# A change to a kernel

A Trainium2 kernel in Tile for eight cores. Each change is traced through the code before it is run; then its result is given, and at the end why.

## The inputs

From the reference program:

~~~python
D_MODEL = 1024
BATCH = 1
SEQ = 256
DEPTH = 1
D_A = D_MODEL // 2
GMLP_GROUPS = 4
GMLP_CHUNK = 128
D_B = D_MODEL // 2
CONV_WIDTH = 31
HEAD_DIM = 64
N_HEADS = D_MODEL // 128
D_C = N_HEADS * HEAD_DIM
MOBA_BLOCK = 256
MOBA_TOPK = 3
Q_CHUNK = 128
N_BRANCH = 3
D_BRANCH = 512
W_IN_COLS = 3 * D_A + 3 * D_B + 4 * D_C + N_BRANCH * D_MODEL
ALPHA = (2 * DEPTH) ** 0.25
BETA = (8 * DEPTH) ** -0.25
LN_EPS = 1e-5
kernel_name = "hybrid_gmlp_conformer_moba_deepnorm"
_first_inputs = setup_float32
_narrow_inputs = setup_float32
~~~

The reference program's inputs, by name, type and shape, before any split over the cores:

~~~text
x: bfloat16 [1, 256, 1024]
w_in: bfloat16 [1, 1024, 8192]
sg_w: bfloat16 [1, 4, 128, 128]
sg_b: bfloat16 [1, 4, 128]
v_ln_g: bfloat16 [1, 512]
v_ln_b: bfloat16 [1, 512]
conv_w: bfloat16 [1, 31, 512]
conv_b: bfloat16 [1, 512]
cv_ln_g: bfloat16 [1, 512]
cv_ln_b: bfloat16 [1, 512]
w_branch: bfloat16 [1, 3, 512, 1024]
w_out: bfloat16 [1, 1024, 1024]
ln_g: bfloat16 [1, 1024]
ln_b: bfloat16 [1, 1024]
~~~

## The kernel

This version passes the check below.

~~~python
import numpy as np
from concourse import mybir, bass
DT = mybir.dt.bfloat16
F32 = mybir.dt.float32
ALU = mybir.AluOpType
ACTF = mybir.ActivationFunctionType
ALL = ("core_a", "core_b", "hbm")
def input_shard_spec():
    return {
        "sg_w": (None, ("core_a", "core_b"), None, None),
        "sg_b": (None, ("core_a", "core_b"), None),
        "v_ln_g": (None, ALL),
        "v_ln_b": (None, ALL),
        "conv_w": (None, None, ALL),
        "conv_b": (None, ALL),
        "cv_ln_g": (None, ALL),
        "cv_ln_b": (None, ALL),
    }
def kernel(tc, ins, outs):
    with tc.manual_schedule():
        body(tc, ins, outs)
def body(tc, ins, outs):
    nc = tc.nc
    V, S, G, P = nc.vector, nc.scalar, nc.gpsimd, nc.tensor
    alpha = 2.0 ** 0.25
    x, out = ins["x"][0], outs[0][0]
    w_in, w_br, w_out = ins["w_in"][0], ins["w_branch"][0], ins["w_out"][0]
    slopes = 2.0 ** -np.arange(1, 9)
    krow_d = nc.inline_tensor((8.0 * slopes[:, None] * np.arange(256)[None, :]).astype(np.float32), name="alibi_rows")
    with tc.sbuf_pool(name="sb", bufs=1) as sb, tc.psum_pool(name="ps", bufs=1) as ps:
        def T(shape, name, dt=DT):
            return sb.tile(shape, dt, name=name)
        def PS(shape, name, dt=F32, tag="sm"):
            return ps.tile(shape, dt, name=name, tag=tag, bufs=(4 if tag == "sm" else 2))
        xs = T([128, 2, 1024], "xs")
        xT = T([128, 8, 256], "xT")
        w0 = T([128, 8, 512], "w0")
        wB = T([128, 8, 2, 64], "wB")
        wU = T([128, 8, 2, 64], "wU")
        wG = T([128, 8, 2, 64], "wG")
        wM = T([128, 8, 2, 64], "wM")
        wb = T([128, 3, 4, 2, 64], "wb")
        wo = T([128, 1024], "wo")
        xr = T([128, 256], "xr")
        krow32 = T([1, 256], "krow32", F32)
        krow = T([1, 256], "krow")
        sgw = T([128, 128], "sgw")
        sgb = T([1, 128], "sgb")
        vb_row = T([1, 64], "vb_row")
        cb_row = T([1, 64], "cb_row")
        colb = T([64, 3], "colb")
        cwt = T([32, 64], "cwt")
        lng = T([128, 256], "lng")
        lnb = T([128, 256], "lnb")
        ident = T([128, 128], "ident")
        maskd = T([128, 128], "maskd")
        fold = T([128, 64], "fold")
        f16 = T([128, 2, 32], "f16")
        ones = T([1, 128], "ones")
        onesc = T([128, 1], "onesc")
        gm = T([128, 128], "gm", F32)
        nhalf = T([128, 2], "nhalf", F32)
        epst = T([128, 1], "epst", F32)
        Gt = T([128, 288], "Gt")
        warm = T([128, 512], "warm")
        junk = T([128, 1], "junk", F32)
        xv = x.rearrange("(t p) d -> p t d", p=128)
        for h in range(2):
            S.dma_start(out=xs[:, :, 512 * h:512 * h + 512], in_=xv[:, :, 512 * h:512 * h + 512])
        V.memset(warm[:], 0.0)
        V.memset(ident[:], 1.0)
        G.affine_select(out=ident[:], in_=ident[:], compare_op=ALU.is_equal, fill=0.0, base=0,
                        pattern=[[-1, 128]], channel_multiplier=1)
        V.memset(cwt[:], 0.0)
        V.memset(junk[:], 0.0)
        S.activation(out=junk[:], in_=junk[:], func=ACTF.Tanh)
        G.dma_start(out=cwt[0:31, :], in_=ins["conv_w"][0])
        G.dma_start(out=sgw[:], in_=ins["sg_w"][0, 0])
        G.dma_start(out=sgb[:], in_=ins["sg_b"][0])
        G.dma_start(out=vb_row[:], in_=ins["v_ln_b"][:, :])
        G.dma_start(out=cb_row[:], in_=ins["conv_b"][:, :])
        for i, nm in enumerate(["v_ln_g", "cv_ln_g", "cv_ln_b"]):
            G.dma_start(out=colb[:, i:i + 1], in_=ins[nm][0].unsqueeze(1))
        pid = nc.sync.partition_id()
        wr = w_in.rearrange("(kc p) c -> p kc c", p=128)
        wty = w_in.rearrange("(kc p) (ty c) -> p kc ty c", p=128, ty=16)
        col0 = pid * 512 + 6 * 512
        for a, b in ((0, 2), (2, 4), (4, 8)):
            nc.sync.dma_start(out=w0[:, a:b, :], in_=wr[:, a:b, bass.ds(col0, 512)])
        def direct(dst, tys):
            for i, ty in enumerate(tys):
                nc.sync.dma_start(out=dst[:, :, i, :], in_=wr[:, :, bass.ds(pid * 64 + 512 * ty, 64)])
        direct(wB, (3, 4))
        direct(wU, (1, 0))
        nc.sync.dma_start(out=krow32[:], in_=krow_d[bass.ds(pid, 1), :])
        direct(wG, (2, 5))
        direct(wM, (14, 15))
        for n in (2, 0, 1):
            wbn = w_br[n].rearrange("(q j) c -> q j c", j=4)
            for hh in range(2):
                nc.sync.dma_start(out=wb[:, n, :, hh, :], in_=wbn[:, :, bass.ds(pid * 64 + 512 * hh, 64)])
        for hh in range(2):
            nc.sync.dma_start(out=wo[64 * hh:64 * hh + 64, :], in_=w_out[bass.ds(pid * 64 + 512 * hh, 64), :])
        nc.sync.dma_start(out=xr[:],
                          in_=x[bass.ds(pid * 32, 32), :].rearrange("t (j f) -> j t f", j=4))
        for t_, nm in ((lng, "ln_g"), (lnb, "ln_b")):
            nc.sync.dma_start(out=t_[:],
                              in_=ins[nm][0].rearrange("(j f) -> j f", j=4).unsqueeze(1).to_broadcast([4, 32, 256]))
        V.memset(ones[:], 1.0)
        V.memset(onesc[:], 1.0)
        V.memset(Gt[:], 0.0)
        V.memset(maskd[:], 0.0)
        V.memset(nhalf[:], -0.5)
        V.memset(epst[:], 4e-5)
        V.memset(f16[:], 0.0)
        G.affine_select(out=maskd[:], in_=maskd[:], compare_op=ALU.is_ge, fill=-1e30, base=0,
                        pattern=[[-1, 128]], channel_multiplier=1)
        V.tensor_tensor(out=fold[:], in0=ident[:, 0:64], in1=ident[:, 64:128], op=ALU.add)
        wps = PS([128, 512], "wps")
        for i in range(7):
            P.matmul(out=wps[:], lhsT=warm[:, 0:128], rhs=warm[:], start=True, stop=True)
        for h in range(2):
            pt = PS([128, 4, 256], "xtp", DT)
            for kc in range(4):
                for t in range(2):
                    P.transpose(out=pt[:, kc, 128 * t:128 * t + 128],
                                in_=xs[:, t, 128 * (4 * h + kc):128 * (4 * h + kc) + 128], identity=ident[:])
            V.tensor_copy(out=xT[:, 4 * h:4 * h + 2, :], in_=pt[:, 0:2, :])
            S.copy(out=xT[:, 4 * h + 2:4 * h + 4, :], in_=pt[:, 2:4, :])
        Dm = T([128, 16, 64], "Dm")
        wTc = T([128, 16], "wTc")
        cwp = PS([64, 32], "cwp", DT)
        P.transpose(out=cwp[:], in_=cwt[:], identity=ident[0:32, 0:32])
        cwv = cwp[:].rearrange("p (m two) -> p two m", two=2)
        for k in range(2):
            V.tensor_scalar(out=wTc[64 * k:64 * k + 64, :], in0=cwv[:, k, :], scalar1=0.5, scalar2=None, op0=ALU.mult)
        G.affine_select(out=sgw[:], in_=sgw[:], compare_op=ALU.is_ge, fill=0.0, base=0,
                        pattern=[[-1, 128]], channel_multiplier=1)
        G.tensor_tensor(out=Dm[:], in0=fold[:].unsqueeze(1).to_broadcast([128, 16, 64]),
                        in1=wTc[:].unsqueeze(2).to_broadcast([128, 16, 64]), op=ALU.mult)
        hsb = T([128, 4, 256], "hsb")
        rc = T([64, 8, 256], "rc")
        st_a, st_b = T([128, 12], "st_a", F32), T([128, 12], "st_b", F32)
        sr_a, sr_b = T([128, 8, 12], "sr_a", F32), T([128, 8, 12], "sr_b", F32)
        ybr = [T([64, 256], f"ybr{n}") for n in range(3)]
        ev = [T([128, 4, 256], f"ev{n}") for n in range(3)]
        mixed = T([128, 256], "mixed")
        prt = T([128, 4, 512], "prt")
        rp = T([128, 4, 512], "rp")
        fin = T([128, 256], "fin")
        fa = T([128, 8, 256], "fa")
        q_, k_, cv_, cg_ = [rc[:, i, :] for i in range(4)]
        outs_sh = [rc[:], sr_a[:], sr_b[:], ev[0][:], ev[1][:], ev[2][:], rp[:], fa[:]]
        with tc.collective(replica_groups=[list(range(8))], shared_outs=outs_sh, sems=11) as cc:
            sem = list(cc.sems)
            def snd(i, dst, src, kw):
                inc = cc.remote_dma_broadcast_einops(dst, src, remote_sem=sem[i], **kw)
                return lambda: cc.wait_inc(sem[i], inc, acquire=[dst])
            AG = dict(repeat="R p f -> S p R f")
            E2 = dict(repeat="R (p j) t -> S (R p) j t", sizes={"p": 16})
            acc = PS([128, 4, 256], "acc", F32, "acc")
            for kc in range(8):
                for g in range(4):
                    P.matmul(out=acc[:, g, :], lhsT=w0[:, kc, g:512:4], rhs=xT[:, kc, :],
                             start=(kc == 0 and g % 2 == 0), stop=(kc == 7), skip_group_check=True)
            V.tensor_copy(out=hsb[:, 0:2, :], in_=acc[:, 0:2, :])
            S.copy(out=hsb[:, 2:4, :], in_=acc[:, 2:4, :])
            w_rc = snd(0, rc[:], hsb[:], dict(rearrange="R (S i) g t -> S (i g) R t", sizes={"i": 16}))
            def dmm(w, name):
                o = PS([128, 256], name)
                for kc in range(8):
                    P.matmul(out=o[:], lhsT=w[:, kc, :, :].rearrange("p a b -> p (a b)"), rhs=xT[:, kc, :],
                             start=(kc == 0), stop=(kc == 7))
                return o
            bp = dmm(wB, "bp")
            thb = T([64, 256], "thb")
            S.activation(out=thb[:], in_=bp[64:128, :], func=ACTF.Tanh, scale=0.5)
            V.scalar_tensor_tensor(out=Gt[0:64, 30:286], in0=thb[:], scalar=1.0, in1=bp[0:64, :], op0=ALU.add, op1=ALU.mult)
            V.tensor_copy(out=Gt[64:128, 29:285], in_=Gt[0:64, 30:286])
            up = dmm(wU, "up")
            vsb, usb = T([64, 256], "vsb"), T([64, 256], "usb")
            S.copy(out=vsb[:], in_=up[0:64, :])
            S.copy(out=usb[:], in_=up[64:128, :])
            cps = PS([128, 2, 64], "cps")
            for t in range(2):
                P.matmul(out=cps[:, t, :], lhsT=ones[:], rhs=cb_row[:], start=(t == 0), stop=False, skip_group_check=True)
            for t in range(2):
                for m in range(16):
                    o = 128 * t + 2 * m
                    P.matmul(out=cps[:, t, :], lhsT=Gt[:, o:o + 128], rhs=Dm[:, m, :],
                             start=False, stop=(m == 15), skip_group_check=True)
            for t in range(2):
                V.bn_stats(out=st_b[:, 6 * t:6 * t + 6], in_=cps[:, t, :])
            w_sb = snd(1, sr_b[:], st_b[:], AG)
            vtp = PS([128, 2, 64], "vtp", DT)
            for t in range(2):
                P.transpose(out=vtp[:, t, :], in_=vsb[:, 128 * t:128 * t + 128], identity=ident[0:64, 0:64])
            vt = T([128, 2, 64], "vt")
            V.tensor_copy(out=vt[:], in_=vtp[:])
            for t in range(2):
                V.bn_stats(out=st_a[:, 6 * t:6 * t + 6], in_=vt[:, t, :])
            w_sa = snd(2, sr_a[:], st_a[:], AG)
            V.tensor_copy(out=krow[:], in_=krow32[:])
            w_rc()
            lg = PS([128, 384], "lg")
            mk = dict(skip_group_check=True, stop=False)
            P.matmul(out=lg[:, 0:128], lhsT=ident[:], rhs=maskd[:], start=True, **mk)
            P.matmul(out=lg[:, 256:384], lhsT=ident[:], rhs=maskd[:], start=False, **mk)
            P.matmul(out=lg[:, 0:128], lhsT=ones[:], rhs=krow[:, 0:128], start=False, **mk)
            P.matmul(out=lg[:, 128:384], lhsT=ones[:], rhs=krow[:], start=False, **mk)
            P.matmul(out=lg[:, 0:128], lhsT=q_[:, 0:128], rhs=k_[:, 0:128], start=False, **mk)
            P.matmul(out=lg[:, 128:384], lhsT=q_[:, 128:256], rhs=k_[:, 0:256], start=False, stop=True, skip_group_check=True)
            cvp = PS([128, 2, 64], "cvp", DT)
            for t in range(2):
                P.transpose(out=cvp[:, t, :], in_=cv_[:, 128 * t:128 * t + 128], identity=ident[0:64, 0:64])
            nmax = T([128, 2], "nmax", F32)
            nm2 = T([128, 2], "nm2", F32)
            rsum = T([128, 2], "rsum", F32)
            rec = T([128, 2], "rec", F32)
            pe_ = T([128, 384], "pe_")
            pn = T([128, 384], "pn")
            rng = [(0, 128), (128, 384)]
            for t in (1, 0):
                V.tensor_reduce(out=nmax[:, t:t + 1], in_=lg[:, rng[t][0]:rng[t][1]], axis=mybir.AxisListType.X,
                                op=ALU.max, negate=True)
                V.tensor_scalar(out=nm2[:, t:t + 1], in0=nmax[:, t:t + 1], scalar1=0.125, scalar2=None, op0=ALU.mult)
            cvt = T([128, 2, 64], "cvt")
            V.tensor_copy(out=cvt[:], in_=cvp[:])
            for t in (1, 0):
                S.activation(out=pe_[:, rng[t][0]:rng[t][1]], in_=lg[:, rng[t][0]:rng[t][1]], func=ACTF.Exp,
                             scale=0.125, bias=nm2[:, t:t + 1], accum_out=rsum[:, t:t + 1])
            for t in (1, 0):
                V.reciprocal(out=rec[:, t:t + 1], in_=rsum[:, t:t + 1])
                V.tensor_scalar(out=pn[:, rng[t][0]:rng[t][1]], in0=pe_[:, rng[t][0]:rng[t][1]],
                                scalar1=rec[:, t:t + 1], scalar2=None, op0=ALU.mult)
            gp = dmm(wG, "gp")
            ths = T([128, 256], "ths")
            sag, sbg = T([64, 256], "sag"), T([64, 256], "sbg")
            S.activation(out=ths[:], in_=gp[:], func=ACTF.Tanh, scale=0.5)
            V.scalar_tensor_tensor(out=sag[:], in0=ths[0:64, :], scalar=1.0, in1=gp[0:64, :], op0=ALU.add, op1=ALU.mult)
            V.scalar_tensor_tensor(out=sbg[:], in0=ths[64:128, :], scalar=1.0, in1=gp[64:128, :], op0=ALU.add, op1=ALU.mult)
            sau = T([64, 256], "sau")
            G.tensor_tensor(out=sau[:], in0=sag[:], in1=usb[:], op=ALU.mult)
            thc, scg = T([64, 256], "thc"), T([64, 256], "scg")
            S.activation(out=thc[:], in_=cg_, func=ACTF.Tanh, scale=0.5)
            V.scalar_tensor_tensor(out=scg[:], in0=thc[:], scalar=1.0, in1=cg_, op0=ALU.add, op1=ALU.mult)
            gt = T([128, 3, 256], "gt")
            wmT = T([128, 128], "wmT")
            wmp = PS([128, 128], "wmp", DT)
            P.transpose(out=wmp[:], in_=sgw[:], identity=ident[:])
            V.tensor_copy(out=wmT[:], in_=wmp[:])
            rs_p = PS([1, 128], "rs_p")
            P.matmul(out=rs_p[:], lhsT=onesc[:], rhs=wmT[:], start=True, stop=True)
            rs = T([1, 128], "rs")
            V.tensor_copy(out=rs[:], in_=rs_p[:])
            zb_p = PS([64, 128], "zb_p")
            P.matmul(out=zb_p[:], lhsT=vb_row[:], rhs=rs[:], start=True, stop=False)
            P.matmul(out=zb_p[:], lhsT=ones[:, 0:64], rhs=sgb[:], start=False, stop=True)
            zb = T([64, 128], "zb", F32)
            V.tensor_copy(out=zb[:], in_=zb_p[:])
            colf = T([64, 6], "colf", F32)
            V.tensor_copy(out=colf[:, 0:3], in_=colb[:])
            V.tensor_scalar(out=colf[:, 3:5], in0=colb[:, 1:3], scalar1=0.5, scalar2=None, op0=ALU.mult)
            ptp = PS([128, 3, 128], "ptp", DT)
            for b in (1, 2, 0):
                P.transpose(out=ptp[:, b, :], in_=pn[:, 128 * b:128 * b + 128], identity=ident[:])
            ptb = T([128, 3, 128], "ptb")
            V.tensor_copy(out=ptb[:], in_=ptp[:])
            ot = PS([64, 256], "ot")
            P.matmul(out=ot[:], lhsT=cvt[:, 0, :], rhs=ptb[:, 0:2, :], start=True, stop=False, skip_group_check=True)
            P.matmul(out=ot[:, 128:256], lhsT=cvt[:, 1, :], rhs=ptb[:, 2, :], start=False, stop=True, skip_group_check=True)
            V.scalar_tensor_tensor(out=ybr[2][:], in0=ot[:], scalar=0.5, in1=scg[:], op0=ALU.mult, op1=ALU.mult)
            w_e2 = snd(3, ev[2][:], ybr[2][:], E2)
            def norm_stats(w, sr, nm):
                w()
                mv = T([128, 2, 2], nm + "mv", F32)
                for t in range(2):
                    V.bn_aggr(out=mv[:, t, :], in_=sr[:, :, 6 * t:6 * t + 6])
                rstd = T([128, 2], nm + "rs", F32)
                G.tensor_scalar(out=rstd[:], in0=mv[:, :, 1], scalar1=1e-5, scalar2=None, op0=ALU.add)
                G.tensor_tensor(out=rstd[:], in0=rstd[:], in1=nhalf[:], op=ALU.pow)
                return mv, rstd
            mvb, rsb = norm_stats(w_sb, sr_b, "b")
            mva, rsa = norm_stats(w_sa, sr_a, "a")
            xn = T([128, 2, 64], "xn")
            for t in range(2):
                V.tensor_scalar(out=xn[:, t, :], in0=cps[:, t, :], scalar1=mvb[:, t, 0:1], scalar2=rsb[:, t:t + 1],
                                op0=ALU.subtract, op1=ALU.mult)
            xnp = PS([64, 256], "xnp", DT)
            for t in range(2):
                P.transpose(out=xnp[:, 128 * t:128 * t + 128], in_=xn[:, t, :], identity=ident[:])
            vn = T([128, 2, 64], "vn")
            for t in range(2):
                V.tensor_scalar(out=vn[:, t, :], in0=vt[:, t, :], scalar1=mva[:, t, 0:1], scalar2=rsa[:, t:t + 1],
                                op0=ALU.subtract, op1=ALU.mult)
            zp = PS([64, 2, 128], "zp")
            for t in range(2):
                P.matmul(out=zp[:, t, :], lhsT=vn[:, t, :], rhs=wmT[:], start=True, stop=True)
            ta = T([64, 256], "ta")
            pre = T([64, 256], "pre", F32)
            pg = T([64, 256], "pg", F32)
            S.activation(out=ta[:], in_=xnp[:], func=ACTF.Tanh, scale=colf[:, 3:4], bias=colf[:, 4:5])
            V.tensor_scalar(out=pre[:], in0=xnp[:], scalar1=colf[:, 3:4], scalar2=colf[:, 4:5], op0=ALU.mult, op1=ALU.add)
            V.scalar_tensor_tensor(out=pg[:], in0=pre[:], scalar=0.5, in1=sbg[:], op0=ALU.mult, op1=ALU.mult)
            V.scalar_tensor_tensor(out=ybr[1][:], in0=ta[:], scalar=1.0, in1=pg[:], op0=ALU.add, op1=ALU.mult)
            w_e1 = snd(4, ev[1][:], ybr[1][:], E2)
            zs = T([64, 2, 128], "zs", F32)
            V.scalar_tensor_tensor(out=zs[:], in0=zp[:], scalar=colf[:, 0:1],
                                   in1=zb[:].unsqueeze(1).to_broadcast([64, 2, 128]), op0=ALU.mult, op1=ALU.add)
            V.scalar_tensor_tensor(out=ybr[0][:], in0=zs[:].rearrange("p a b -> p (a b)"), scalar=0.5, in1=sau[:],
                                   op0=ALU.mult, op1=ALU.mult)
            w_e0 = snd(5, ev[0][:], ybr[0][:], E2)
            mp = dmm(wM, "mp")
            for hh in range(2):
                S.activation(out=gt[64 * hh:64 * hh + 64, 0:2, :], in_=rc[:, 4 + hh:8:2, :], func=ACTF.Tanh, scale=0.5)
            S.activation(out=gt[:, 2, :], in_=mp[:], func=ACTF.Tanh, scale=0.5)
            S.activation(out=junk[:], in_=epst[:], func=ACTF.Sqrt)
            for i in range(4):
                V.tensor_scalar(out=gm[32 * i:32 * i + 32, :].rearrange("p (a b) -> p a b", a=4),
                                in0=ident[32 * i:32 * i + 32, 32 * i:32 * i + 32].unsqueeze(1).to_broadcast([32, 4, 32]),
                                scalar1=1.0 / 1024.0, scalar2=None, op0=ALU.mult)
            f16a = T([128, 16], "f16a", F32)
            V.tensor_reduce(out=f16a[:], in_=ident[:].rearrange("p (r t) -> p t r", r=8), axis=mybir.AxisListType.X, op=ALU.add)
            for a in range(2):
                V.tensor_copy(out=f16[:, a, a:32:2], in_=f16a[:])
            br = PS([128, 4, 256], "br", F32, "acc")
            mm = [T([128, 256], f"mm{n}", F32 if n != 3 else F32) for n in range(4)]
            for n, w in ((2, w_e2), (1, w_e1), (0, w_e0)):
                w()
                for j in range(4):
                    P.matmul(out=br[:, n, :], lhsT=wb[:, n, j, :, :].rearrange("p a b -> p (a b)"), rhs=ev[n][:, j, :],
                             start=(j == 0), stop=(j == 3))
                V.scalar_tensor_tensor(out=mm[n][:], in0=gt[:, n, :], scalar=1.0, in1=br[:, n, :], op0=ALU.add, op1=ALU.mult)
                if n == 1:
                    V.tensor_tensor(out=mm[3][:], in0=mm[2][:], in1=mm[1][:], op=ALU.add)
            V.tensor_tensor(out=mixed[:], in0=mm[3][:], in1=mm[0][:], op=ALU.add)
            wr_ = []
            for i in range(4):
                tt, h = i // 2, i % 2
                pp = PS([128, 512], "pp")
                P.matmul(out=pp[:], lhsT=mixed[:, tt:256:2], rhs=wo[:, 512 * h:512 * h + 512],
                         start=True, stop=True)
                (V.tensor_copy if i % 2 == 0 else S.copy)(out=prt[:, i, :], in_=pp[:])
                wr_.append(snd(6 + i, rp[:, i, :], prt[:, i, :],
                               dict(rearrange="R (S t) c -> S (R t) c", sizes={"t": 16})))
            po = PS([128, 256], "po")
            for i in range(4):
                tt, h = i // 2, i % 2
                wr_[i]()
                for jj in range(2):
                    j = 2 * h + jj
                    P.matmul(out=po[32 * j:32 * j + 32, :], lhsT=f16[:, tt, :], rhs=rp[:, i, 256 * jj:256 * jj + 256],
                             start=(tt == 0), stop=(tt == 1), tile_position=(0, 32 * j), skip_group_check=True)
            res = T([128, 256], "res", F32)
            sq = T([128, 256], "sq", F32)
            st = T([128, 2], "st", F32)
            V.scalar_tensor_tensor(out=res[:], in0=xr[:], scalar=2 * alpha, in1=po[:], op0=ALU.mult, op1=ALU.add,
                                   accum_out=st[:, 0:1])
            V.scalar_tensor_tensor(out=sq[:], in0=res[:], scalar=1.0, in1=res[:], op0=ALU.mult, op1=ALU.mult,
                                   accum_out=st[:, 1:2])
            sp = PS([128, 2], "sp")
            P.matmul(out=sp[:], lhsT=gm[:], rhs=st[:], start=True, stop=True)
            mm_ = T([128, 2], "mmo", F32)
            m2 = T([128, 2], "m2", F32)
            V.tensor_copy(out=mm_[:], in_=sp[:])
            V.scalar_tensor_tensor(out=m2[:, 0:1], in0=mm_[:, 0:1], scalar=mm_[:, 0:1], in1=mm_[:, 1:2],
                                   op0=ALU.mult, op1=ALU.subtract)
            S.activation(out=m2[:, 1:2], in_=m2[:, 0:1], func=ACTF.Sqrt, scale=-1.0, bias=epst[:])
            f1 = T([128, 256], "f1", F32)
            V.scalar_tensor_tensor(out=f1[:], in0=res[:], scalar=mm_[:, 0:1], in1=lng[:], op0=ALU.subtract, op1=ALU.mult)
            V.reciprocal(out=m2[:, 1:2], in_=m2[:, 1:2])
            V.scalar_tensor_tensor(out=fin[:], in0=f1[:], scalar=m2[:, 1:2], in1=lnb[:], op0=ALU.mult, op1=ALU.add)
            snd(10, fa[:], fin[:], AG)()
        ov = out.rearrange("(r t) (j f) -> j t r f", r=8, j=4)
        for j in range(4):
            (nc.sync if j % 2 == 0 else S).dma_start(
                out=ov[j], in_=fa[32 * j:32 * j + 32, :, :])
~~~

## The check

Each version is built for the chip and then run in the instruction-level simulator with its race detector on. The run must end, and the outputs must be finite and agree with the reference within bounds. A version can fail by a data race, a semaphore race, a deadlock, NaN or inf, wrong values, a read of memory that it has not written, or a refusal by the build. The simulator fills memory that was never written with NaN and refuses most reads of bytes that still belong to an earlier tile. Tile gives a tile its slot at its first write; tiles of one tag take their slots in the order in which the code first writes them, while other ready work may be reordered; a deadlock over slots is found when the kernel is built. The race detector takes semaphore waits and drains, with what follows from them, as order. Queue order serves between TensorE's matmuls and transposes, except in the row-tile case below; on another engine it does not order a compute instruction's write after an earlier compute instruction's read, whatever the distance. It also counts as data races, when nothing orders them, two engines on one PSUM bank and 32-partition quadrant, reads included; two matmuls from different row tiles of one tiling mode into one bank and quadrant; and two Pool instructions in which different Q7 cores both read or both write the same 16 partitions, the cores being counted from each operand's start partition. A wait on an engine's compute instruction covers its earlier compute instructions. Most reads of SBUF or PSUM bytes last written under another tensor's name are refused, padding included.

## Change 1, to the kernel above

~~~diff
--- before.py
+++ after.py
@@ -30,8 +30,8 @@
     with tc.sbuf_pool(name="sb", bufs=1) as sb, tc.psum_pool(name="ps", bufs=1) as ps:
         def T(shape, name, dt=DT):
             return sb.tile(shape, dt, name=name)
-        def PS(shape, name, dt=F32, tag="sm"):
-            return ps.tile(shape, dt, name=name, tag=tag, bufs=(4 if tag == "sm" else 2))
+        def PS(shape, name, dt=F32):
+            return ps.tile(shape, dt, name=name, tag="sm", bufs=7)
         xs = T([128, 2, 1024], "xs")
         xT = T([128, 8, 256], "xT")
         w0 = T([128, 8, 512], "w0")
@@ -48,7 +48,9 @@
         sgb = T([1, 128], "sgb")
         vb_row = T([1, 64], "vb_row")
         cb_row = T([1, 64], "cb_row")
-        colb = T([64, 3], "colb")
+        cvb_row = T([1, 64], "cvb_row")
+        vg_bc = T([128, 64], "vg_bc")
+        cvg_bc = T([128, 64], "cvg_bc")
         cwt = T([32, 64], "cwt")
         lng = T([128, 256], "lng")
         lnb = T([128, 256], "lnb")
@@ -64,80 +66,6 @@
         Gt = T([128, 288], "Gt")
         warm = T([128, 512], "warm")
         junk = T([128, 1], "junk", F32)
-        xv = x.rearrange("(t p) d -> p t d", p=128)
-        for h in range(2):
-            S.dma_start(out=xs[:, :, 512 * h:512 * h + 512], in_=xv[:, :, 512 * h:512 * h + 512])
-        V.memset(warm[:], 0.0)
-        V.memset(ident[:], 1.0)
-        G.affine_select(out=ident[:], in_=ident[:], compare_op=ALU.is_equal, fill=0.0, base=0,
-                        pattern=[[-1, 128]], channel_multiplier=1)
-        V.memset(cwt[:], 0.0)
-        V.memset(junk[:], 0.0)
-        S.activation(out=junk[:], in_=junk[:], func=ACTF.Tanh)
-        G.dma_start(out=cwt[0:31, :], in_=ins["conv_w"][0])
-        G.dma_start(out=sgw[:], in_=ins["sg_w"][0, 0])
-        G.dma_start(out=sgb[:], in_=ins["sg_b"][0])
-        G.dma_start(out=vb_row[:], in_=ins["v_ln_b"][:, :])
-        G.dma_start(out=cb_row[:], in_=ins["conv_b"][:, :])
-        for i, nm in enumerate(["v_ln_g", "cv_ln_g", "cv_ln_b"]):
-            G.dma_start(out=colb[:, i:i + 1], in_=ins[nm][0].unsqueeze(1))
-        pid = nc.sync.partition_id()
-        wr = w_in.rearrange("(kc p) c -> p kc c", p=128)
-        wty = w_in.rearrange("(kc p) (ty c) -> p kc ty c", p=128, ty=16)
-        col0 = pid * 512 + 6 * 512
-        for a, b in ((0, 2), (2, 4), (4, 8)):
-            nc.sync.dma_start(out=w0[:, a:b, :], in_=wr[:, a:b, bass.ds(col0, 512)])
-        def direct(dst, tys):
-            for i, ty in enumerate(tys):
-                nc.sync.dma_start(out=dst[:, :, i, :], in_=wr[:, :, bass.ds(pid * 64 + 512 * ty, 64)])
-        direct(wB, (3, 4))
-        direct(wU, (1, 0))
-        nc.sync.dma_start(out=krow32[:], in_=krow_d[bass.ds(pid, 1), :])
-        direct(wG, (2, 5))
-        direct(wM, (14, 15))
-        for n in (2, 0, 1):
-            wbn = w_br[n].rearrange("(q j) c -> q j c", j=4)
-            for hh in range(2):
-                nc.sync.dma_start(out=wb[:, n, :, hh, :], in_=wbn[:, :, bass.ds(pid * 64 + 512 * hh, 64)])
-        for hh in range(2):
-            nc.sync.dma_start(out=wo[64 * hh:64 * hh + 64, :], in_=w_out[bass.ds(pid * 64 + 512 * hh, 64), :])
-        nc.sync.dma_start(out=xr[:],
-                          in_=x[bass.ds(pid * 32, 32), :].rearrange("t (j f) -> j t f", j=4))
-        for t_, nm in ((lng, "ln_g"), (lnb, "ln_b")):
-            nc.sync.dma_start(out=t_[:],
-                              in_=ins[nm][0].rearrange("(j f) -> j f", j=4).unsqueeze(1).to_broadcast([4, 32, 256]))
-        V.memset(ones[:], 1.0)
-        V.memset(onesc[:], 1.0)
-        V.memset(Gt[:], 0.0)
-        V.memset(maskd[:], 0.0)
-        V.memset(nhalf[:], -0.5)
-        V.memset(epst[:], 4e-5)
-        V.memset(f16[:], 0.0)
-        G.affine_select(out=maskd[:], in_=maskd[:], compare_op=ALU.is_ge, fill=-1e30, base=0,
-                        pattern=[[-1, 128]], channel_multiplier=1)
-        V.tensor_tensor(out=fold[:], in0=ident[:, 0:64], in1=ident[:, 64:128], op=ALU.add)
-        wps = PS([128, 512], "wps")
-        for i in range(7):
-            P.matmul(out=wps[:], lhsT=warm[:, 0:128], rhs=warm[:], start=True, stop=True)
-        for h in range(2):
-            pt = PS([128, 4, 256], "xtp", DT)
-            for kc in range(4):
-                for t in range(2):
-                    P.transpose(out=pt[:, kc, 128 * t:128 * t + 128],
-                                in_=xs[:, t, 128 * (4 * h + kc):128 * (4 * h + kc) + 128], identity=ident[:])
-            V.tensor_copy(out=xT[:, 4 * h:4 * h + 2, :], in_=pt[:, 0:2, :])
-            S.copy(out=xT[:, 4 * h + 2:4 * h + 4, :], in_=pt[:, 2:4, :])
-        Dm = T([128, 16, 64], "Dm")
-        wTc = T([128, 16], "wTc")
-        cwp = PS([64, 32], "cwp", DT)
-        P.transpose(out=cwp[:], in_=cwt[:], identity=ident[0:32, 0:32])
-        cwv = cwp[:].rearrange("p (m two) -> p two m", two=2)
-        for k in range(2):
-            V.tensor_scalar(out=wTc[64 * k:64 * k + 64, :], in0=cwv[:, k, :], scalar1=0.5, scalar2=None, op0=ALU.mult)
-        G.affine_select(out=sgw[:], in_=sgw[:], compare_op=ALU.is_ge, fill=0.0, base=0,
-                        pattern=[[-1, 128]], channel_multiplier=1)
-        G.tensor_tensor(out=Dm[:], in0=fold[:].unsqueeze(1).to_broadcast([128, 16, 64]),
-                        in1=wTc[:].unsqueeze(2).to_broadcast([128, 16, 64]), op=ALU.mult)
         hsb = T([128, 4, 256], "hsb")
         rc = T([64, 8, 256], "rc")
         st_a, st_b = T([128, 12], "st_a", F32), T([128, 12], "st_b", F32)
@@ -150,6 +78,14 @@
         fin = T([128, 256], "fin")
         fa = T([128, 8, 256], "fa")
         q_, k_, cv_, cg_ = [rc[:, i, :] for i in range(4)]
+        wps = ps.tile([128, 512], F32, name="wps", tag="wps", bufs=1)
+        def fill(n, w=256):
+            for _ in range(n):
+                P.matmul(out=wps[:, 0:w], lhsT=warm[:, 0:128], rhs=warm[:, 0:w], start=True, stop=True)
+        xv = x.rearrange("(t p) d -> p t d", p=128)
+        for h in range(2):
+            S.dma_start(out=xs[:, :, 512 * h:512 * h + 512], in_=xv[:, :, 512 * h:512 * h + 512])
+        pid = nc.sync.partition_id()
         outs_sh = [rc[:], sr_a[:], sr_b[:], ev[0][:], ev[1][:], ev[2][:], rp[:], fa[:]]
         with tc.collective(replica_groups=[list(range(8))], shared_outs=outs_sh, sems=11) as cc:
             sem = list(cc.sems)
@@ -158,14 +94,99 @@
                 return lambda: cc.wait_inc(sem[i], inc, acquire=[dst])
             AG = dict(repeat="R p f -> S p R f")
             E2 = dict(repeat="R (p j) t -> S (R p) j t", sizes={"p": 16})
-            acc = PS([128, 4, 256], "acc", F32, "acc")
+            V.memset(warm[:], 0.0)
+            V.memset(ident[:], 1.0)
+            V.memset(cwt[:], 0.0)
+            V.memset(junk[:], 0.0)
+            V.memset(maskd[:], 0.0)
+            G.affine_select(out=ident[:], in_=ident[:], compare_op=ALU.is_equal, fill=0.0, base=0,
+                            pattern=[[-1, 128]], channel_multiplier=1)
+            G.dma_start(out=cwt[0:31, :], in_=ins["conv_w"][0])
+            G.dma_start(out=sgw[:], in_=ins["sg_w"][0, 0])
+            S.activation(out=junk[:], in_=junk[:], func=ACTF.Tanh)
+            wr = w_in.rearrange("(kc p) c -> p kc c", p=128)
+            col0 = pid * 512 + 6 * 512
+            for a, b in ((0, 2), (2, 4), (4, 8)):
+                nc.sync.dma_start(out=w0[:, a:b, :], in_=wr[:, a:b, bass.ds(col0, 512)])
+            def direct(dst, tys):
+                for i, ty in enumerate(tys):
+                    nc.sync.dma_start(out=dst[:, :, i, :], in_=wr[:, :, bass.ds(pid * 64 + 512 * ty, 64)])
+            direct(wB, (3, 4))
+            direct(wU, (1, 0))
+            nc.sync.dma_start(out=krow32[:], in_=krow_d[bass.ds(pid, 1), :])
+            V.memset(ones[:], 1.0)
+            V.memset(onesc[:], 1.0)
+            V.memset(Gt[:], 0.0)
+            V.memset(nhalf[:], -0.5)
+            V.memset(epst[:], 4e-5)
+            V.memset(f16[:], 0.0)
+            V.tensor_tensor(out=fold[:], in0=ident[:, 0:64], in1=ident[:, 64:128], op=ALU.add)
+            G.affine_select(out=maskd[:], in_=maskd[:], compare_op=ALU.is_ge, fill=-1e30, base=0,
+                            pattern=[[-1, 128]], channel_multiplier=1)
+            for t_, nm in ((sgb, "sg_b"), (vb_row, "v_ln_b"), (cb_row, "conv_b"), (cvb_row, "cv_ln_b")):
+                G.dma_start(out=t_[:], in_=(ins[nm][0] if nm == "sg_b" else ins[nm][:, :]))
+            G.dma_start(out=cvg_bc[:], in_=ins["cv_ln_g"][:, :].to_broadcast([128, 64]))
+            G.dma_start(out=vg_bc[:], in_=ins["v_ln_g"][:, :].to_broadcast([128, 64]))
+            fill(11)
+            for h in range(4):
+                pt = PS([128, 2, 256], "xtp", DT)
+                for kc in range(2):
+                    for t in range(2):
+                        P.transpose(out=pt[:, kc, 128 * t:128 * t + 128],
+                                    in_=xs[:, t, 128 * (2 * h + kc):128 * (2 * h + kc) + 128], identity=ident[:])
+                (V.tensor_copy if h % 2 == 0 else S.copy)(out=xT[:, 2 * h:2 * h + 2, :], in_=pt[:])
+            Dm = T([128, 16, 64], "Dm")
+            wTc = T([128, 16], "wTc")
+            cwp = PS([64, 32], "cwp", DT)
+            P.transpose(out=cwp[:], in_=cwt[:], identity=ident[0:32, 0:32])
+            cwv = cwp[:].rearrange("p (m two) -> p two m", two=2)
+            for k in range(2):
+                V.tensor_scalar(out=wTc[64 * k:64 * k + 64, :], in0=cwv[:, k, :], scalar1=0.5, scalar2=None, op0=ALU.mult)
+            G.affine_select(out=sgw[:], in_=sgw[:], compare_op=ALU.is_ge, fill=0.0, base=0,
+                            pattern=[[-1, 128]], channel_multiplier=1)
+            G.tensor_tensor(out=Dm[:], in0=fold[:].unsqueeze(1).to_broadcast([128, 16, 64]),
+                            in1=wTc[:].unsqueeze(2).to_broadcast([128, 16, 64]), op=ALU.mult)
+            fill(2)
+            acc = [PS([128, 2, 256], f"acc{i}") for i in range(2)]
             for kc in range(8):
                 for g in range(4):
-                    P.matmul(out=acc[:, g, :], lhsT=w0[:, kc, g:512:4], rhs=xT[:, kc, :],
+                    P.matmul(out=acc[g // 2][:, g % 2, :], lhsT=w0[:, kc, g:512:4], rhs=xT[:, kc, :],
                              start=(kc == 0 and g % 2 == 0), stop=(kc == 7), skip_group_check=True)
-            V.tensor_copy(out=hsb[:, 0:2, :], in_=acc[:, 0:2, :])
-            S.copy(out=hsb[:, 2:4, :], in_=acc[:, 2:4, :])
+                if kc == 3:
+                    wmT = T([128, 128], "wmT")
+                    wmp = PS([128, 128], "wmp", DT)
+                    P.transpose(out=wmp[:], in_=sgw[:], identity=ident[:])
+                    V.tensor_copy(out=wmT[:], in_=wmp[:])
+                if kc == 5:
+                    rs_p = PS([1, 128], "rs_p")
+                    P.matmul(out=rs_p[:], lhsT=onesc[:], rhs=wmT[:], start=True, stop=True)
+                    rs = T([1, 128], "rs")
+                    V.tensor_copy(out=rs[:], in_=rs_p[:])
+                    for i in range(4):
+                        V.tensor_scalar(out=gm[32 * i:32 * i + 32, :].rearrange("p (a b) -> p a b", a=4),
+                                        in0=ident[32 * i:32 * i + 32, 32 * i:32 * i + 32].unsqueeze(1).to_broadcast([32, 4, 32]),
+                                        scalar1=1.0 / 1024.0, scalar2=None, op0=ALU.mult)
+                    f16a = T([128, 16], "f16a", F32)
+                    V.tensor_reduce(out=f16a[:], in_=ident[:].rearrange("p (r t) -> p t r", r=8),
+                                    axis=mybir.AxisListType.X, op=ALU.add)
+                    for a in range(2):
+                        V.tensor_copy(out=f16[:, a, a:32:2], in_=f16a[:])
+            V.tensor_copy(out=wG[0:1, 0, 0, 0:1], in_=acc[0][0:1, 0, 0:1])
+            V.tensor_copy(out=hsb[:, 0:2, :], in_=acc[0][:])
+            S.copy(out=hsb[:, 2:4, :], in_=acc[1][:])
             w_rc = snd(0, rc[:], hsb[:], dict(rearrange="R (S i) g t -> S (i g) R t", sizes={"i": 16}))
+            direct(wG, (2, 5))
+            direct(wM, (14, 15))
+            for n in (2, 0, 1):
+                wbn = w_br[n].rearrange("(q j) c -> q j c", j=4)
+                for hh in range(2):
+                    nc.sync.dma_start(out=wb[:, n, :, hh, :], in_=wbn[:, :, bass.ds(pid * 64 + 512 * hh, 64)])
+            for hh in range(2):
+                nc.sync.dma_start(out=wo[64 * hh:64 * hh + 64, :], in_=w_out[bass.ds(pid * 64 + 512 * hh, 64), :])
+            nc.sync.dma_start(out=xr[:], in_=x[bass.ds(pid * 32, 32), :].rearrange("t (j f) -> j t f", j=4))
+            for t_, nm in ((lng, "ln_g"), (lnb, "ln_b")):
+                nc.sync.dma_start(out=t_[:],
+                                  in_=ins[nm][0].rearrange("(j f) -> j f", j=4).unsqueeze(1).to_broadcast([4, 32, 256]))
             def dmm(w, name):
                 o = PS([128, 256], name)
                 for kc in range(8):
@@ -177,6 +198,7 @@
             S.activation(out=thb[:], in_=bp[64:128, :], func=ACTF.Tanh, scale=0.5)
             V.scalar_tensor_tensor(out=Gt[0:64, 30:286], in0=thb[:], scalar=1.0, in1=bp[0:64, :], op0=ALU.add, op1=ALU.mult)
             V.tensor_copy(out=Gt[64:128, 29:285], in_=Gt[0:64, 30:286])
+            V.tensor_copy(out=krow[:], in_=krow32[:])
             up = dmm(wU, "up")
             vsb, usb = T([64, 256], "vsb"), T([64, 256], "usb")
             S.copy(out=vsb[:], in_=up[0:64, :])
@@ -189,27 +211,26 @@
                     o = 128 * t + 2 * m
                     P.matmul(out=cps[:, t, :], lhsT=Gt[:, o:o + 128], rhs=Dm[:, m, :],
                              start=False, stop=(m == 15), skip_group_check=True)
-            for t in range(2):
-                V.bn_stats(out=st_b[:, 6 * t:6 * t + 6], in_=cps[:, t, :])
-            w_sb = snd(1, sr_b[:], st_b[:], AG)
             vtp = PS([128, 2, 64], "vtp", DT)
             for t in range(2):
                 P.transpose(out=vtp[:, t, :], in_=vsb[:, 128 * t:128 * t + 128], identity=ident[0:64, 0:64])
-            vt = T([128, 2, 64], "vt")
-            V.tensor_copy(out=vt[:], in_=vtp[:])
-            for t in range(2):
-                V.bn_stats(out=st_a[:, 6 * t:6 * t + 6], in_=vt[:, t, :])
-            w_sa = snd(2, sr_a[:], st_a[:], AG)
-            V.tensor_copy(out=krow[:], in_=krow32[:])
-            w_rc()
             lg = PS([128, 384], "lg")
             mk = dict(skip_group_check=True, stop=False)
             P.matmul(out=lg[:, 0:128], lhsT=ident[:], rhs=maskd[:], start=True, **mk)
             P.matmul(out=lg[:, 256:384], lhsT=ident[:], rhs=maskd[:], start=False, **mk)
             P.matmul(out=lg[:, 0:128], lhsT=ones[:], rhs=krow[:, 0:128], start=False, **mk)
             P.matmul(out=lg[:, 128:384], lhsT=ones[:], rhs=krow[:], start=False, **mk)
-            P.matmul(out=lg[:, 0:128], lhsT=q_[:, 0:128], rhs=k_[:, 0:128], start=False, **mk)
+            for t in range(2):
+                V.bn_stats(out=st_b[:, 6 * t:6 * t + 6], in_=cps[:, t, :])
+            w_sb = snd(1, sr_b[:], st_b[:], AG)
+            for t in range(2):
+                V.bn_stats(out=st_a[:, 6 * t:6 * t + 6], in_=vtp[:, t, :])
+            w_sa = snd(2, sr_a[:], st_a[:], AG)
+            w_rc()
             P.matmul(out=lg[:, 128:384], lhsT=q_[:, 128:256], rhs=k_[:, 0:256], start=False, stop=True, skip_group_check=True)
+            P.matmul(out=lg[:, 0:128], lhsT=q_[:, 0:128], rhs=k_[:, 0:128], start=False, stop=True, skip_group_check=True)
+            thc, scg = T([64, 256], "thc"), T([64, 256], "scg")
+            S.activation(out=thc[:], in_=cg_, func=ACTF.Tanh, scale=0.5)
             cvp = PS([128, 2, 64], "cvp", DT)
             for t in range(2):
                 P.transpose(out=cvp[:, t, :], in_=cv_[:, 128 * t:128 * t + 128], identity=ident[0:64, 0:64])
@@ -225,112 +246,89 @@
                                 op=ALU.max, negate=True)
                 V.tensor_scalar(out=nm2[:, t:t + 1], in0=nmax[:, t:t + 1], scalar1=0.125, scalar2=None, op0=ALU.mult)
             cvt = T([128, 2, 64], "cvt")
-            V.tensor_copy(out=cvt[:], in_=cvp[:])
             for t in (1, 0):
                 S.activation(out=pe_[:, rng[t][0]:rng[t][1]], in_=lg[:, rng[t][0]:rng[t][1]], func=ACTF.Exp,
                              scale=0.125, bias=nm2[:, t:t + 1], accum_out=rsum[:, t:t + 1])
-            for t in (1, 0):
-                V.reciprocal(out=rec[:, t:t + 1], in_=rsum[:, t:t + 1])
-                V.tensor_scalar(out=pn[:, rng[t][0]:rng[t][1]], in0=pe_[:, rng[t][0]:rng[t][1]],
-                                scalar1=rec[:, t:t + 1], scalar2=None, op0=ALU.mult)
-            gp = dmm(wG, "gp")
-            ths = T([128, 256], "ths")
-            sag, sbg = T([64, 256], "sag"), T([64, 256], "sbg")
-            S.activation(out=ths[:], in_=gp[:], func=ACTF.Tanh, scale=0.5)
-            V.scalar_tensor_tensor(out=sag[:], in0=ths[0:64, :], scalar=1.0, in1=gp[0:64, :], op0=ALU.add, op1=ALU.mult)
-            V.scalar_tensor_tensor(out=sbg[:], in0=ths[64:128, :], scalar=1.0, in1=gp[64:128, :], op0=ALU.add, op1=ALU.mult)
-            sau = T([64, 256], "sau")
-            G.tensor_tensor(out=sau[:], in0=sag[:], in1=usb[:], op=ALU.mult)
-            thc, scg = T([64, 256], "thc"), T([64, 256], "scg")
-            S.activation(out=thc[:], in_=cg_, func=ACTF.Tanh, scale=0.5)
-            V.scalar_tensor_tensor(out=scg[:], in0=thc[:], scalar=1.0, in1=cg_, op0=ALU.add, op1=ALU.mult)
-            gt = T([128, 3, 256], "gt")
-            wmT = T([128, 128], "wmT")
-            wmp = PS([128, 128], "wmp", DT)
-            P.transpose(out=wmp[:], in_=sgw[:], identity=ident[:])
-            V.tensor_copy(out=wmT[:], in_=wmp[:])
-            rs_p = PS([1, 128], "rs_p")
-            P.matmul(out=rs_p[:], lhsT=onesc[:], rhs=wmT[:], start=True, stop=True)
-            rs = T([1, 128], "rs")
-            V.tensor_copy(out=rs[:], in_=rs_p[:])
-            zb_p = PS([64, 128], "zb_p")
-            P.matmul(out=zb_p[:], lhsT=vb_row[:], rhs=rs[:], start=True, stop=False)
-            P.matmul(out=zb_p[:], lhsT=ones[:, 0:64], rhs=sgb[:], start=False, stop=True)
-            zb = T([64, 128], "zb", F32)
-            V.tensor_copy(out=zb[:], in_=zb_p[:])
-            colf = T([64, 6], "colf", F32)
-            V.tensor_copy(out=colf[:, 0:3], in_=colb[:])
-            V.tensor_scalar(out=colf[:, 3:5], in0=colb[:, 1:3], scalar1=0.5, scalar2=None, op0=ALU.mult)
-            ptp = PS([128, 3, 128], "ptp", DT)
-            for b in (1, 2, 0):
-                P.transpose(out=ptp[:, b, :], in_=pn[:, 128 * b:128 * b + 128], identity=ident[:])
-            ptb = T([128, 3, 128], "ptb")
-            V.tensor_copy(out=ptb[:], in_=ptp[:])
-            ot = PS([64, 256], "ot")
-            P.matmul(out=ot[:], lhsT=cvt[:, 0, :], rhs=ptb[:, 0:2, :], start=True, stop=False, skip_group_check=True)
-            P.matmul(out=ot[:, 128:256], lhsT=cvt[:, 1, :], rhs=ptb[:, 2, :], start=False, stop=True, skip_group_check=True)
-            V.scalar_tensor_tensor(out=ybr[2][:], in0=ot[:], scalar=0.5, in1=scg[:], op0=ALU.mult, op1=ALU.mult)
-            w_e2 = snd(3, ev[2][:], ybr[2][:], E2)
-            def norm_stats(w, sr, nm):
+            V.tensor_copy(out=cvt[:], in_=cvp[:])
+            def norm_stats(w, sr, nm, src, gbc):
                 w()
                 mv = T([128, 2, 2], nm + "mv", F32)
                 for t in range(2):
                     V.bn_aggr(out=mv[:, t, :], in_=sr[:, :, 6 * t:6 * t + 6])
                 rstd = T([128, 2], nm + "rs", F32)
-                G.tensor_scalar(out=rstd[:], in0=mv[:, :, 1], scalar1=1e-5, scalar2=None, op0=ALU.add)
-                G.tensor_tensor(out=rstd[:], in0=rstd[:], in1=nhalf[:], op=ALU.pow)
-                return mv, rstd
-            mvb, rsb = norm_stats(w_sb, sr_b, "b")
-            mva, rsa = norm_stats(w_sa, sr_a, "a")
+                G.tensor_scalar(out=rstd[:], in0=mv[:, :, 1], scalar1=1e-5, scalar2=-0.5, op0=ALU.add, op1=ALU.pow)
+                xg = T([128, 2, 64], nm + "xg", F32)
+                for t in range(2):
+                    V.scalar_tensor_tensor(out=xg[:, t, :], in0=src[:, t, :], scalar=mv[:, t, 0:1], in1=gbc[:],
+                                           op0=ALU.subtract, op1=ALU.mult)
+                return xg, rstd
+            xgb, rsb = norm_stats(w_sb, sr_b, "b", cps, cvg_bc)
+            for t in (1, 0):
+                V.reciprocal(out=rec[:, t:t + 1], in_=rsum[:, t:t + 1])
+                V.tensor_scalar(out=pn[:, rng[t][0]:rng[t][1]], in0=pe_[:, rng[t][0]:rng[t][1]],
+                                scalar1=rec[:, t:t + 1], scalar2=None, op0=ALU.mult)
+            V.scalar_tensor_tensor(out=scg[:], in0=thc[:], scalar=1.0, in1=cg_, op0=ALU.add, op1=ALU.mult)
+            gp = dmm(wG, "gp")
+            ptp = PS([128, 3, 128], "ptp", DT)
+            for b in (1, 2, 0):
+                P.transpose(out=ptp[:, b, :], in_=pn[:, 128 * b:128 * b + 128], identity=ident[:])
+            ptb = T([128, 3, 128], "ptb")
+            S.copy(out=ptb[:], in_=ptp[:])
+            ths = T([128, 256], "ths")
+            sag, sbg = T([64, 256], "sag"), T([64, 256], "sbg")
+            S.activation(out=ths[:], in_=gp[:], func=ACTF.Tanh, scale=0.5)
+            xga, rsa = norm_stats(w_sa, sr_a, "a", vtp, vg_bc)
+            ot = PS([64, 256], "ot")
+            P.matmul(out=ot[:], lhsT=cvt[:, 0, :], rhs=ptb[:, 0:2, :], start=True, stop=False, skip_group_check=True)
+            P.matmul(out=ot[:, 128:256], lhsT=cvt[:, 1, :], rhs=ptb[:, 2, :], start=False, stop=True, skip_group_check=True)
             xn = T([128, 2, 64], "xn")
             for t in range(2):
-                V.tensor_scalar(out=xn[:, t, :], in0=cps[:, t, :], scalar1=mvb[:, t, 0:1], scalar2=rsb[:, t:t + 1],
-                                op0=ALU.subtract, op1=ALU.mult)
-            xnp = PS([64, 256], "xnp", DT)
-            for t in range(2):
-                P.transpose(out=xnp[:, 128 * t:128 * t + 128], in_=xn[:, t, :], identity=ident[:])
-            vn = T([128, 2, 64], "vn")
-            for t in range(2):
-                V.tensor_scalar(out=vn[:, t, :], in0=vt[:, t, :], scalar1=mva[:, t, 0:1], scalar2=rsa[:, t:t + 1],
-                                op0=ALU.subtract, op1=ALU.mult)
-            zp = PS([64, 2, 128], "zp")
-            for t in range(2):
-                P.matmul(out=zp[:, t, :], lhsT=vn[:, t, :], rhs=wmT[:], start=True, stop=True)
+                V.tensor_scalar(out=xn[:, t, :], in0=xgb[:, t, :], scalar1=rsb[:, t:t + 1], scalar2=None, op0=ALU.mult)
+            xnp = PS([64, 256], "xnp")
+            for t in range(2):
+                P.matmul(out=xnp[:, 128 * t:128 * t + 128], lhsT=cvb_row[:], rhs=ones[:], start=(t == 0), **mk)
+            for t in range(2):
+                P.matmul(out=xnp[:, 128 * t:128 * t + 128], lhsT=xn[:, t, :], rhs=ident[:], start=False, stop=True,
+                         skip_group_check=True)
+            V.scalar_tensor_tensor(out=ybr[2][:], in0=ot[:], scalar=0.5, in1=scg[:], op0=ALU.mult, op1=ALU.mult)
+            w_e2 = snd(3, ev[2][:], ybr[2][:], E2)
+            V.scalar_tensor_tensor(out=sbg[:], in0=ths[64:128, :], scalar=1.0, in1=gp[64:128, :], op0=ALU.add, op1=ALU.mult)
             ta = T([64, 256], "ta")
-            pre = T([64, 256], "pre", F32)
             pg = T([64, 256], "pg", F32)
-            S.activation(out=ta[:], in_=xnp[:], func=ACTF.Tanh, scale=colf[:, 3:4], bias=colf[:, 4:5])
-            V.tensor_scalar(out=pre[:], in0=xnp[:], scalar1=colf[:, 3:4], scalar2=colf[:, 4:5], op0=ALU.mult, op1=ALU.add)
-            V.scalar_tensor_tensor(out=pg[:], in0=pre[:], scalar=0.5, in1=sbg[:], op0=ALU.mult, op1=ALU.mult)
+            S.activation(out=ta[:], in_=xnp[:], func=ACTF.Tanh, scale=0.5)
+            V.scalar_tensor_tensor(out=pg[:], in0=xnp[:], scalar=0.25, in1=sbg[:], op0=ALU.mult, op1=ALU.mult)
             V.scalar_tensor_tensor(out=ybr[1][:], in0=ta[:], scalar=1.0, in1=pg[:], op0=ALU.add, op1=ALU.mult)
             w_e1 = snd(4, ev[1][:], ybr[1][:], E2)
-            zs = T([64, 2, 128], "zs", F32)
-            V.scalar_tensor_tensor(out=zs[:], in0=zp[:], scalar=colf[:, 0:1],
-                                   in1=zb[:].unsqueeze(1).to_broadcast([64, 2, 128]), op0=ALU.mult, op1=ALU.add)
-            V.scalar_tensor_tensor(out=ybr[0][:], in0=zs[:].rearrange("p a b -> p (a b)"), scalar=0.5, in1=sau[:],
+            V.scalar_tensor_tensor(out=sag[:], in0=ths[0:64, :], scalar=1.0, in1=gp[0:64, :], op0=ALU.add, op1=ALU.mult)
+            sau = T([64, 256], "sau")
+            V.tensor_tensor(out=sau[:], in0=sag[:], in1=usb[:], op=ALU.mult)
+            vn = T([128, 2, 64], "vn")
+            for t in range(2):
+                V.tensor_scalar(out=vn[:, t, :], in0=xga[:, t, :], scalar1=rsa[:, t:t + 1], scalar2=None, op0=ALU.mult)
+            zp = PS([64, 2, 128], "zp")
+            for t in range(2):
+                P.matmul(out=zp[:, t, :], lhsT=vb_row[:], rhs=rs[:], start=(t == 0), **mk)
+                P.matmul(out=zp[:, t, :], lhsT=ones[:, 0:64], rhs=sgb[:], start=False, **mk)
+            for t in range(2):
+                P.matmul(out=zp[:, t, :], lhsT=vn[:, t, :], rhs=wmT[:], start=False, stop=True, skip_group_check=True)
+            V.scalar_tensor_tensor(out=ybr[0][:], in0=zp[:].rearrange("p a b -> p (a b)"), scalar=0.5, in1=sau[:],
                                    op0=ALU.mult, op1=ALU.mult)
             w_e0 = snd(5, ev[0][:], ybr[0][:], E2)
+            gt = T([128, 3, 256], "gt")
             mp = dmm(wM, "mp")
             for hh in range(2):
                 S.activation(out=gt[64 * hh:64 * hh + 64, 0:2, :], in_=rc[:, 4 + hh:8:2, :], func=ACTF.Tanh, scale=0.5)
             S.activation(out=gt[:, 2, :], in_=mp[:], func=ACTF.Tanh, scale=0.5)
             S.activation(out=junk[:], in_=epst[:], func=ACTF.Sqrt)
-            for i in range(4):
-                V.tensor_scalar(out=gm[32 * i:32 * i + 32, :].rearrange("p (a b) -> p a b", a=4),
-                                in0=ident[32 * i:32 * i + 32, 32 * i:32 * i + 32].unsqueeze(1).to_broadcast([32, 4, 32]),
-                                scalar1=1.0 / 1024.0, scalar2=None, op0=ALU.mult)
-            f16a = T([128, 16], "f16a", F32)
-            V.tensor_reduce(out=f16a[:], in_=ident[:].rearrange("p (r t) -> p t r", r=8), axis=mybir.AxisListType.X, op=ALU.add)
-            for a in range(2):
-                V.tensor_copy(out=f16[:, a, a:32:2], in_=f16a[:])
-            br = PS([128, 4, 256], "br", F32, "acc")
-            mm = [T([128, 256], f"mm{n}", F32 if n != 3 else F32) for n in range(4)]
+            br = {n: PS([128, 256], f"br{n}") for n in (2, 1, 0)}
+            mm = [T([128, 256], f"mm{n}", F32) for n in range(4)]
             for n, w in ((2, w_e2), (1, w_e1), (0, w_e0)):
                 w()
                 for j in range(4):
-                    P.matmul(out=br[:, n, :], lhsT=wb[:, n, j, :, :].rearrange("p a b -> p (a b)"), rhs=ev[n][:, j, :],
+                    P.matmul(out=br[n][:], lhsT=wb[:, n, j, :, :].rearrange("p a b -> p (a b)"), rhs=ev[n][:, j, :],
                              start=(j == 0), stop=(j == 3))
-                V.scalar_tensor_tensor(out=mm[n][:], in0=gt[:, n, :], scalar=1.0, in1=br[:, n, :], op0=ALU.add, op1=ALU.mult)
+                fill(3)
+                V.scalar_tensor_tensor(out=mm[n][:], in0=gt[:, n, :], scalar=1.0, in1=br[n][:], op0=ALU.add, op1=ALU.mult)
                 if n == 1:
                     V.tensor_tensor(out=mm[3][:], in0=mm[2][:], in1=mm[1][:], op=ALU.add)
             V.tensor_tensor(out=mixed[:], in0=mm[3][:], in1=mm[0][:], op=ALU.add)
@@ -338,11 +336,11 @@
             for i in range(4):
                 tt, h = i // 2, i % 2
                 pp = PS([128, 512], "pp")
-                P.matmul(out=pp[:], lhsT=mixed[:, tt:256:2], rhs=wo[:, 512 * h:512 * h + 512],
-                         start=True, stop=True)
+                P.matmul(out=pp[:], lhsT=mixed[:, tt:256:2], rhs=wo[:, 512 * h:512 * h + 512], start=True, stop=True)
                 (V.tensor_copy if i % 2 == 0 else S.copy)(out=prt[:, i, :], in_=pp[:])
                 wr_.append(snd(6 + i, rp[:, i, :], prt[:, i, :],
                                dict(rearrange="R (S t) c -> S (R t) c", sizes={"t": 16})))
+            fill(6)
             po = PS([128, 256], "po")
             for i in range(4):
                 tt, h = i // 2, i % 2
@@ -351,6 +349,7 @@
                     j = 2 * h + jj
                     P.matmul(out=po[32 * j:32 * j + 32, :], lhsT=f16[:, tt, :], rhs=rp[:, i, 256 * jj:256 * jj + 256],
                              start=(tt == 0), stop=(tt == 1), tile_position=(0, 32 * j), skip_group_check=True)
+            fill(4)
             res = T([128, 256], "res", F32)
             sq = T([128, 256], "sq", F32)
             st = T([128, 2], "st", F32)
@@ -373,5 +372,4 @@
             snd(10, fa[:], fin[:], AG)()
         ov = out.rearrange("(r t) (j f) -> j t r f", r=8, j=4)
         for j in range(4):
-            (nc.sync if j % 2 == 0 else S).dma_start(
-                out=ov[j], in_=fa[32 * j:32 * j + 32, :, :])
+            (nc.sync if j % 2 == 0 else S).dma_start(out=ov[j], in_=fa[32 * j:32 * j + 32, :, :])
~~~

### Trace

1. Hunks, in order.
 - `PS`: one PSUM tag "sm" with 7 buffers; the "acc" tag is dropped.
 - Tiles: `colb` goes; `cvb_row`, `vg_bc`, `cvg_bc` arrive.
 - Setup block removed and re-entered inside `tc.collective`; `wps` gets its own one-buffer tag, and `fill` issues dummy matmuls.
 - Transposes now use four `xtp` tiles; `acc` becomes two tiles; `wmT`, `rs`, `gm` and `f16` are built during the `kc` loop.
 - A one-element copy into `wG` precedes its loads; the late loads move after send 0.
 - `krow`, the `lg` matmuls, the statistics sends and `w_rc()` are reordered; `vt` disappears.
 - `norm_stats` multiplies by a broadcast gain; the biases enter `xnp` and `zp` by K=1 matmuls; `colf`, `zb`, `zs` and `pre` disappear.
 - `br` becomes three tiles; fills are added before and after `po`.

2. PSUM space. "sm" takes 7 slots, `wps` takes one. The largest "sm" tiles are `acc0`/`acc1` at 2·256·4 = 2048 bytes and `pp` at 512·4 = 2048, one bank each. `lg` is 1536, `xtp` 1024. Total is 8 banks, exactly what a core has.

3. Does the slot rotation close a cycle? First writes in order:
 - 0–3 xtp, 4 cwp, 5 acc0, 6 acc1, 7 wmp, 8 rs_p, 9 bp, 10 up, 11 cps, 12 vtp, 13 lg, 14 cvp, 15 gp, 16 ptp, 17 ot, 18 xnp, 19 zp, 20 mp, 21–23 br2, br1, br0, 24–27 pp, 28 po, 29 sp.

 Tile n needs at worst the slot of tile n−7.
 - wmp (7) inside the `kc` loop needs xtp0, last read by its copy before the loop. It does not need acc0 or acc1.
 - rs_p needs xtp1; bp needs xtp2; cps needs cwp, read by the `wTc` writes.
 - vtp needs acc0 and lg needs acc1, both done at the `hsb` copies.
 - xnp (18) needs cps, whose last reader is `xgb`, coded earlier. zp (19) needs vtp, last read in `xga`, also earlier.
 - mp needs lg, done after the Exp pair; br1 needs gp, last read by `sag`; pp3 needs mp, read by the last Tanh; po needs br2.

 Every releasing instruction stands before the tile that takes the slot, so the rotation is satisfiable.

4. `fill` writes only `wps[:, 0:w]`, with `warm` written by `V.memset(warm[:], 0.0)` first. Nobody reads `wps`, and every writer is TensorE at full K=128. No second engine touches that bank.

5. Setup move. Is each byte written before its read? `ident` is memset, then selected on Pool, then read by `fold` and the transposes. `cwt` is memset, then loaded in rows 0–30. `junk` is memset before Tanh. `f16` is memset and then filled at `kc == 5`. `ones` and `Gt` are memset before `bp`, `cps` and `xnp`. `xs` is loaded ahead of the collective. All closed by code order.

6. The broadcasts: `ins["cv_ln_g"][:, :].to_broadcast([128, 64])`. The spec shards dimension 1 over all eight cores, so the input is [1,64] and repeats over 128 partitions as a DMA source. The Trainium skill's DMA page lets a source repeat. `sgb` gets [1,128], and `cvb_row` [1,64]. Legal.

7. `acc`. At kc=0, g=0 starts bank 0 and g=1 writes without start into cleared columns, so it overwrites; g=2 and g=3 do the same in the other bank. At kc=3 the transpose goes to `wmp` and at kc=5 to `rs_p`, other banks, so no accumulation bit of `acc` is cleared. At kc=7 both halves finish. The V and S copies read different banks.

8. `V.tensor_copy(out=wG[0:1, 0, 0, 0:1], in_=acc[0][0:1, 0, 0:1])` then `direct(wG, (2, 5))`. Could the stray element survive? The i=0 DMA writes partition 0, kc 0, column 0 again, later in code; Tile places a write-after-write wait. The i=1 DMA is disjoint from the element. It serves as a gate for the sync queue. `gp` reads `wG` after both DMAs. Nothing before the gate waits for a load behind it: `wB`, `wU`, `krow32` stand ahead of it, so no circular wait.

9. `lg`. The first matmul starts and clears the bank. Mask lands in 0:128 and 256:384. The `krow` matmul over 128:384 overwrites 128:256 and adds in 256:384. After `w_rc()` the two q·k matmuls add. The sum is the same as before; only the order of the last two changes. Does the reduce on 128:384 collide with the last matmul on 0:128? Both share a bank, but Tile tracks dependencies by bank within a tensor, and the matmul precedes the reduce. The Exp reads follow both reduces by the same tracking. Closed.

10. The statistics now read `vtp` straight from PSUM. It is bf16, and a VectorE read may be any dtype. `src[:, t, :]` is the only PSUM tensor input of the `xg` instruction; `gbc` is SBUF and the mean is a pointer scalar. `cps` likewise. Row counts and shapes agree: [128,64] against [128,64].

11. `G.tensor_scalar(... scalar1=1e-5, scalar2=-0.5, op0=ALU.add, op1=ALU.pow)`. The operands are SBUF fp32, so Pool touches no PSUM. Pool already ran `pow` as a tensor_tensor with −0.5, so the operation exists there; whether the tensor_scalar form accepts it as op1 is not stated by the Trainium skill. The value is (var+1e-5)^−0.5. It also removes a Pool instruction reading the previous Pool result.

12. Values in branch b. Formerly `pre` = 0.5(xn·g+b) and `pg` = 0.5·pre·sbg. Now `xnp` = xn·g+b, Tanh uses scale 0.5, and `pg` = 0.25·xnp·sbg. Equal. The matmul pair: `cvb_row` [1,64] with `ones` [1,128] gives b over tokens; `xn` [128,64] with `ident` gives the transpose. t=0 starts, t=1 overwrites cleared columns, then both add. `xnp` is now fp32, as an accumulating matmul needs. The K=1 and K=128 matmuls are of different tiling modes, the mixture `lg` holds too.

13. Branch a. Formerly zp·g + (vb·rs + sg_b). Now `vn` carries g, and the two K=1 matmuls add vb·rs and sg_b before `vn` is applied with `wmT`. t=0's first matmul starts; t=1's overwrites cleared columns; all later ones add. g depends on the output row only, so folding it into `vn` is exact up to bf16 rounding. `sau` moves to VectorE with both inputs at partition 0.

14. Attention: `cvt` and `pn` only shift; `ptb` shifts and is now written by `S.copy`, and `S.copy` out of bf16 PSUM into SBUF is legal. `thc` reads `cg_` after `w_rc()`.

15. Semaphores and tail. Indices 0–10 over 11 semaphores, one send each. Every send precedes its wait: 0, 1, 2, then `w_rc`, `w_sb`, `w_sa`; then 3, 4, 5 and their waits. No core waits for something it issues only afterwards. `br[2]`, `br[1]`, `br[0]` sit in separate banks with their own starts. `po`'s column tiles write separate quadrants; the fills around them go to `wps`.

16. Weighing. No step ends in a fault. The riskiest new access is the reuse of PSUM slots for `xnp` and `zp`, at worst from `cps` and `vtp`, closed by the `xg` reads coded earlier; next comes the gate element in `wG`, closed by the i=0 DMA that rewrites it. The remaining doubt is the builder's acceptance of `pow` in Pool's tensor_scalar. The forecast is a pass.

Verdict before the run: it passes the check (chance of passing: 86 in 100).

### Result

The version was refused by the build.

~~~text
AssertionError: tensor_scalar on nc.gpsimd: op0=add and op1=pow must each be one of bypass, add, subtract, mult, max, min, is_equal, is_gt, is_ge, is_le, is_lt, the Pool engine's TENSOR_SCALAR op set (neuron-cc: NCC_IXCG966 "Instruction engine check failed (Pool)"; a bit-vector op pair is a Vector-engine-only form there, NCC_IBIR766). not_equal and the bit-vector ops run on nc.vector.tensor_scalar; divide, pow, mod and abs_max on neither engine's tensor_scalar
~~~

## Trying a fix

The message refuses a tensor_scalar on nc.gpsimd with op0=add and op1=pow: pow is not among the Pool engine's tensor_scalar operations, and it adds that nc.vector.tensor_scalar has no pow either. The only line with that pair is the rstd write in norm_stats, `scalar1=1e-5, scalar2=-0.5, op0=ALU.add, op1=ALU.pow`. The change set the fault off by folding two Pool instructions into this one; step 11 had left its acceptance open. A repair has to supply (var + 1e-5) to the power -0.5 by forms the build takes. Moving the line to VectorE would meet the same refusal. The passing kernel adds with tensor_scalar and raises with tensor_tensor against nhalf, which is still allocated and filled with -0.5. No other printed tensor_scalar uses pow, divide, mod or abs_max.

~~~diff
--- before.py
+++ after.py
@@ -257,5 +257,6 @@
                     V.bn_aggr(out=mv[:, t, :], in_=sr[:, :, 6 * t:6 * t + 6])
                 rstd = T([128, 2], nm + "rs", F32)
-                G.tensor_scalar(out=rstd[:], in0=mv[:, :, 1], scalar1=1e-5, scalar2=-0.5, op0=ALU.add, op1=ALU.pow)
+                G.tensor_scalar(out=rstd[:], in0=mv[:, :, 1], scalar1=1e-5, scalar2=None, op0=ALU.add)
+                G.tensor_tensor(out=rstd[:], in0=rstd[:], in1=nhalf[:], op=ALU.pow)
                 xg = T([128, 2, 64], nm + "xg", F32)
                 for t in range(2):
~~~

Both replacement lines stand in the passing kernel with the same shapes and dtypes, so the refused form is gone. All operands start at partition 0, so each Q7 core stays on its own partitions, and nhalf is memset before either call. No tile or PSUM slot is added. What remains is a fault the early refusal hid, in the broadcast gain loads, the reordered lg group or the seven-slot rotation; each recounts cleanly, so a pass is likelier. Chance of passing: 85 in 100.

The patched version passed the check.

The run confirms that the build takes the split pair and that the rest of the change passes the check with it; it was not run on a chip. The patch cures the fault for the check and adds no order beyond the data dependence between the two instructions. It gives up one small part of the change, the single Pool instruction for `rstd`. The other hunks were run only together, so none is proven alone.

## Why change 1 failed

A Pool `tensor_scalar` and a Pool `tensor_tensor` have different operation sets, and each operation of a fused pair must be in the set of the instruction that carries it. The rule comes from the message. Before the change these lines were protected because `pow` appeared only as `G.tensor_tensor(out=rstd[:], in0=rstd[:], in1=nhalf[:], op=ALU.pow)`, after an addition with `scalar2=None`.

On a chip. The build refuses this version, so no program exists and nothing reaches a chip.

The trace in hindsight. Step 11 stood on the faulty line. It quoted `op0=ALU.add, op1=ALU.pow`, left the acceptance of `pow` in this form open, and then let the line go because Pool already ran `pow` as a `tensor_tensor`. Step 16 repeated the doubt and still forecast a pass.

The printed code held a warning. The starting kernel, otherwise quick to fuse two operations on VectorE, kept `scalar1=1e-5, scalar2=None, op0=ALU.add` apart and spent a whole tile, `nhalf`, on a constant exponent. In the failing version `nhalf` is still memset but nothing reads it; the patched version reads it again. That suggested that the form was unavailable, though the exact operation set appears only in the message.

Step 3 holds on a recount. By its own numbering br1 (22) needs at worst the slot of gp (15), the last pp (27) that of mp (20), and po (28) that of br2 (21). The patched version adds no PSUM tile, and its build found no deadlock over slots.

To carry over. When a change puts an operation into a `tensor_scalar`, alone or fused with another, check each of `op0` and `op1` against the set that this instruction has on its engine. By the message, `pow` is in neither the Pool nor the VectorE set, and its use in Pool's `tensor_tensor` does not carry over.
